# A change to a kernel

A Trainium2 kernel in raw Bass. Each change is traced through the code before it is run; then its result is given, and at the end why.

## The inputs

From the reference program:

~~~python
D_MODEL = 2048
BATCH = 1
SEQ = 256
DEPTH = 1
MIX_WIDTH = D_MODEL
HEAD_DIM = 128
ATTN_WIDTH = MIX_WIDTH // 2
ATTN_HEADS = ATTN_WIDTH // HEAD_DIM
POOL_WIDTH = MIX_WIDTH - ATTN_WIDTH
POOL_WINDOWS = (2, 4, 8, 16)
POOL_GROUPS = len(POOL_WINDOWS)
POOL_GROUP_WIDTH = POOL_WIDTH // POOL_GROUPS
IN_WIDTH = 3 * ATTN_WIDTH + POOL_WIDTH
MOBA_BLOCK = 256
MOBA_TOPK = 3
Q_CHUNK = 64
REL_BUCKETS = 32
REL_MAX_DIST = 1024
D_FF = 256 * ((8 * D_MODEL // 3 + 255) // 256)
CONV_WIDTH = 3
EPS = 1e-6
NEG = -1e30
DEPTH_2 = 2
N_META = 16
GRID_W = 64
EPS_2 = 1e-5
N_EVEN = (DEPTH_2 + 1) // 2
N_ODD = DEPTH_2 // 2
SSD_HEAD_DIM = 64
SSD_WIDTH = D_MODEL
SSD_HEADS = SSD_WIDTH // SSD_HEAD_DIM
SSD_GROUPS = 8
SSD_STATE = 128
SSD_GN = SSD_GROUPS * SSD_STATE
SSD_CONV = 5
SSD_CONV_CH = SSD_WIDTH + 2 * SSD_GN
CHUNK = 128
CONV_WIDTH_2 = D_MODEL
CONV_KERNEL = 31
IN_E = sum(IN_E_SIZES)
OUT_E = SSD_WIDTH + CONV_WIDTH_2
NA_HEAD_DIM = 64
NA_WIDTH = D_MODEL
NA_KH = 8
NA_KW = 16
def setup_inputs(seed=0):
    out = dict(first_inputs(seed))
    for name, value in second_inputs(seed + 1).items():
        if name != "x":
            out[name + "_2"] = value
    return out
def setup_inputs(seed=0):
    import zlib
    import numpy as np
    out = dict(_drawn_inputs(seed))
    spreads = {}
    factors = {'attn_norm_g': 3.832,
     'q_norm_g': 8.0,
     'k_norm_g': 8.0,
     'ffn_norm_g': 3.633,
     'conv_b': 7.642,
     'e_norm_g_2': 3.909,
     'e_conv_b_2': 3.938,
     'e_ssd_norm_g_2': 6.029,
     'e_dw_b_2': 8.0,
     'e_ln_g_2': 8.0,
     'e_ln_b_2': 8.0,
     'o_norm_g_2': 8.0,
     'o_rpb_2': 8.0,
     'final_norm_g_2': 22.183,
     'e_D_2': 64.0}
    for name, (base, spread) in spreads.items():
        noise = np.random.default_rng([zlib.crc32(name.encode()), seed]).standard_normal(out[name].shape)
        drawn = base * np.exp(spread * noise) if base else spread * noise
        out[name] = __import__('jax').numpy.asarray(drawn.astype(out[name].dtype))
    for name, factor in factors.items():
        out[name] = (out[name] * factor).astype(out[name].dtype)
    return out
~~~

## The kernel

This version passes the check below. Parts that the changes do not touch are left out, as marked.

~~~python
from contextlib import ExitStack
import concourse.bass as bass
import numpy as np
from concourse import mybir
P = 128
D = 2048
KT = D // P
META = 16
SEQ = 256
TOK = META + SEQ
HEADS = 8
FF = 5632
# ... lines 13 to 15 left out
LEAD = 3
EPS1, EPS2 = 1e-6, 1e-5
NEG = -1e30
# ... lines 19 to 24 stand in the diff
BF16 = mybir.dt.bfloat16
ALU = mybir.AluOpType
ACT = mybir.ActivationFunctionType
AX = mybir.AxisListType.X
ADD, SUB, MUL, MAX = ALU.add, ALU.subtract, ALU.mult, ALU.max
PHASES = {
    "pin": (4, 4, 2), "qkv": (4, 12, 6), "mix": (8, 4, 2), "up": (44, 4, 2), "down": (8, 12, 2),
    "dt": (1, 4, 1), "xbc": (1, 8, 4), "ssd": (3, 24, 12), "ssd6": (1, 12, 6), "ssd7": (1, 4, 2), "glu": (8, 12, 6), "outa": (4, 8, 4),
    "outb": (8, 4, 2), "na": (16, 8, 4), "naout": (8, 4, 2),
# ... lines 34 to 59 left out
    def at(self, per, extra):
        n = per * self.add + extra
        return self.pair * (2 * per) + n if not isinstance(self.pair, int) else 2 * per * self.pair + n
# ... lines 63 to 67 left out
def program(nc, io):
    ctx = ExitStack()
    with ctx:
        base = 16512
        arena = [base]
        def at(name, cols, dtype=F32, offset=None):
            size = 2 if dtype == BF16 else 4
            shape, n = [P, cols], cols * size
            if offset is None:
                offset = arena[0]
                arena[0] += -(-n // 32) * 32
            return nc.alloc_sbuf_tensor_at(name, shape, dtype, offset=offset)
# ... lines 80 to 86 left out
        Y2 = Y + FT * SEQ * 4
        arena[0] = Y2 + FT * SEQ * 4
        vec = at("vec", NVEC)
# ... lines 90 to 96 stand in the diff
        nv = at("nv", TOK)
        nt = at("nt", TOK)
        corr = at("corr", 64)
# ... lines 100 to 151 left out
        za = [nv, nt]
# ... lines 153 to 159 left out
        ars = at("ars", TOK, F32, w + 11008)
        lt = [at(f"lt{n}", TOK, F32, w + 12096 + n * 1088) for n in range(2)]
        lsq = at("lsq", 2 * TOK, F32, w + 15360)
# ... lines 163 to 178 stand in the diff
        result = at("result", KT * SEQ, F32, n0 + 20480)
        brow = nc.dram_tensor("bias_row", (HEADS, 384), F32, kind="Internal").ap()
        brows = nc.dram_tensor("bias_rows", (P, HEADS * 384), F32, kind="Internal").ap()
        arows = nc.dram_tensor("decay_rows", (64, TOK), F32, kind="Internal").ap()
        nrows = nc.dram_tensor("rpb_rows", (2 * NPAIR, 7, 64 * P), F32, kind="Internal").ap()
        bank = [ctx.enter_context(nc.psum_tensor(f"bank{n}", [P, 512], F32)) for n in range(8)]
# ... lines 185 to 191 left out
        def sem(name):
            if name not in sems:
                sems[name] = ctx.enter_context(nc.semaphore(name))
            return sems[name]
# ... lines 196 to 201 left out
        def tile(phase, i, k):
            return i * PHASES[phase][2] + (first(phase, 2) + k)
        def pbank(phase, k):
            return bank[(first(phase, 2) + k) % 2]
        def wait_chunk_done(eng, phase, i, j):
            eng.wait_ge(sem("chunk_done"), chunk(phase, i, j) + (1 + RING))
        def wait_lo(eng, phase, i, j):
            eng.wait_ge(sem("lo_done"), chunk(phase, i, j) + (1 + RING))
        class Chain:
# ... lines 211 to 215 left out
            def mark(self, ins):
                ins.then_inc(self.sem, 1)
                self.k += 1
# ... lines 219 to 223 left out
            def link(self, ins):
                self.mark(ins)
                self.wait()
# ... lines 227 to 230 left out
        def tok(t, k, i, per, off, n, wide=TOK):
# ... lines 232 to 234 left out
            return t[:, bass.ds(i * (per * wide) + (k * wide + off), n)]
        def vcol(name, k=0, i=0, per=0, rows=P):
            o = VECS[name][0] + k
            if isinstance(i, int):
                return vec[0:rows, o + per * i:o + per * i + 1]
            return vec[0:rows, bass.ds(i * per + o, 1)]
        def ncol(t, k, i, per, rows=P):
            if isinstance(i, int):
                return t[0:rows, k + per * i:k + per * i + 1]
            return t[0:rows, bass.ds(i * per + k, 1)]
# ... lines 245 to 249 left out
        def _(sp):
            def x_part(q):
                part = slice(q * 4 * TOK, (q + 1) * 4 * TOK)
                sp.dma_start(x[:, part], io["x_tok"][:, part]).then_inc(sem(f"x_in{q}"), 16)
            def load(phase, i, j, weights, tiles, k, off, width):
                s = j % RING
                sp.wait_ge(sem("lo_done"), chunk(phase, i, j) + 1)
# ... lines 257 to 259 left out
                sp.dma_start(raw[s][:, 0:width], src[:, off:off + width]).then_inc(sem(f"raw_in{s}"), 16)
            def stream(phase, weights, tiles, per_tile, width=CW, first_tile=0):
# ... lines 262 to 269 left out
                else:
                    with sp.Fori(0, n) as i:
# ... lines 272 to 275 left out
            sp.dma_start(vec[:, 0:NFIRST], io["vecs"][:, 0:NFIRST]).then_inc(sem("vec_in"), 16)
            sp.dma_start(raw[0][:, 0:CW // 2], io["w_p"][0][:, 0:CW // 2]).then_inc(sem("raw_first"), 16)
            x_part(0)
            sp.dma_start(raw[0][:, CW // 2:CW], io["w_p"][0][:, CW // 2:CW]).then_inc(sem("raw_in0"), 16)
# ... lines 280 to 282 left out
            sp.dma_start(onehot[0:33, :], io["c_onehot"][0:33, :]).then_inc(sem("onehot_in"), 16)
            for n in range(4, 10):
                pin_load(n)
            sp.dma_start(ident[:, :], io["c_ident"]).then_inc(sem("consts_in"), 16)
            sp.dma_start(corr[:, :], io["c_corr"]).then_inc(sem("consts_in"), 16)
            for n in range(10, 16):
                pin_load(n)
            for n in range(4):
                for j in range(12):
                    load("qkv", n, j, io["w_qkv"], 6, j // 2, (j % 2) * CW, CW)
                if n == 0:
                    sp.dma_start(vec[:, NFIRST:NVEC], io["vecs"][:, NFIRST:NVEC]).then_inc(sem("vec_in2"), 16)
                if n == 1:
                    for m in range(2):
                        sp.dma_start(poolw[m][:, :], io["w_pool"][m]).then_inc(sem("poolw_in"), 16)
                if n == 2:
                    sp.dma_start(tri[:, :].bitcast(F32), io["c_tri"]).then_inc(sem("mask_in"), 16)
                    sp.dma_start(cmask[:, :], io["c_cmask"]).then_inc(sem("mask_in"), 16)
            for n, half in enumerate((1, 0)):
                for j in range(4):
                    load("mix", n, j, io["w_mix"], 0, j, half * CW, CW)
            with sp.Fori(2, 8) as i:
                for j in range(4):
                    load("mix", i, j, io["w_mix"], 2, j // 2, (j % 2) * CW, CW)
            def rpb_row(n):
                src = bass.AP(tensor=io["rpb"].tensor, offset=(4 + n) * P,
                              ap=[[15 * P, 2 * NPAIR], [0, 64], [1, P]])
                sp.dma_start(nrows[:, n].rearrange("h (q n) -> h q n", q=64),
# ... lines 311 to 328 left out
            sp.wait_ge(sem("nrows_out"), 16 * 7)
            with sp.Fori(0, NPAIR) as i:
                for j in range(4):
                    load("na", i, j, io["w_na"], 4, j // 2, (j % 2) * CW, CW)
# ... lines 333 to 343 stand in the diff
                load("naout", n // 4, n % 4, io["w_naout"], 0, tile_, half * CW, CW)
            with sp.Fori(2, 8) as i:
                for j in range(4):
                    load("naout", i, j, io["w_naout"], 2, j // 2, (j % 2) * CW, CW)
            for n, (lo_, hi_) in enumerate(STORES):
                sp.wait_ge(sem("result_ready"), n + 1)
                o = slice(lo_ * SEQ, hi_ * SEQ)
                sp.dma_start(io["out"][:, o], result[:, o]).then_inc(sem("stored"), 16)
            sp.wait_ge(sem("stored"), 16 * len(STORES))
        @block.gpsimd
        def _(pool):
            pool.sem_inc(sem("btr_free"), 2)
            G = nc.gpsimd
# ... lines 357 to 359 left out
            gch.mark(G.memset(p3(praw, 0, 8, 0, META), 0.0))
            pool.wait_ge(sem("brow_ready"), 1)
            G.dma_start(brow[:, :], browt[0:HEADS, :]).then_inc(sem("brow_out"), 16)
            gch.mark(G.memset(p3(pa, 0, 8, 0, META), 0.0))
            pool.wait_ge(sem("brow_out"), 16)
            G.dma_start(brows[:, :], brow.rearrange("h n -> (h n)").unsqueeze(0).to_broadcast([P, HEADS * 384])
                        ).then_inc(sem("brows_out"), 16)
            gch.mark(G.memset(p3(pb, 2, 8, 0, META, 2), 0.0))
            pool.wait_ge(sem("brows_out"), 16)
            bt = btab[:, :].rearrange("p (h n) -> p h n", h=HEADS)
            G.dma_start(bt[:, :, 0:P], bass.AP(tensor=brows.tensor, offset=255, ap=[
                [HEADS * 384 - 1, P], [384, HEADS], [1, P]])).then_inc(sem("btab_in"), 16)
            G.dma_start(bt[:, :, P:384], bass.AP(tensor=brows.tensor, offset=127, ap=[
                [HEADS * 384 - 1, P], [384, HEADS], [1, SEQ]])).then_inc(sem("btab_in"), 16)
            def window(out, src, lo_, shift, so, ss):
                gch.link(G.tensor_tensor(p3(out, lo_, 8, META, TOK, so), p3(src, lo_, 8, META, TOK, ss),
                                         p3(src, lo_, 8, META - shift, TOK - shift, ss), ADD))
            def mixed(g, src, shift):
                w_ = 2 << g
                edge = p3(src, 2 * g, 2 * g + 2, META, 2 * META, shift)
                gch.link(G.tensor_tensor(
                    edge, edge, corr[:, META * g:META * g + META].unsqueeze(1).to_broadcast([P, 2, META]), MUL))
                mean_, p_ = p3(src, 2 * g, 2 * g + 2, META, TOK, shift), p3(praw, 2 * g, 2 * g + 2, META, TOK)
                gch.link(G.tensor_scalar(mean_, mean_, 1.0 / w_, None, MUL))
                G.tensor_tensor(p_, mean_, p_, SUB).then_inc(sem("mixed_ready"), 1)
# ... lines 385 to 396 left out
            def decay_rows(g, v):
                k, d = divmod(v, 2)
                row = arows[32 * d + 4 * g + 2 * k:32 * d + 4 * g + 2 * k + 2, :]
                row = row.rearrange("h n -> (h n)").unsqueeze(0).to_broadcast([P, 2 * TOK])
                G.dma_start(bc[v][:, :], row).then_inc(sem(f"bc_in{v}"), 16)
            def clamp(g, k):
# ... lines 403 to 405 left out
                for h in range(2):
                    for n, (rows, o, w_) in enumerate(SEGS):
                        c, t0 = n * 64 + 4 * g + 2 * k + h, h * TOK + FROM[0][n]
                        ins = G.tensor_scalar(ef[k][0:rows, h * DW + o:h * DW + o + w_], bc[2 * k][0:rows, t0:t0 + w_],
                                              acsr[0:rows, c:c + 1], 0.0, SUB, ALU.min)
                ins.then_inc(sem("clamped"), 1)
            pool.wait_ge(sem("dt_abs"), 1)
            for n in range(4):
                G.memset(pad5[n][:, 0:2], 0.0)
                ins = G.memset(pad5[n][:, TOK + 2:TOK + 4], 0.0)
            ins.then_inc(sem("edges_ready"), 1)
            for n in range(2):
                for h in range(2):
                    G.memset(ef[n][:, h * DW + 416:h * DW + 432], 0.0)
                    G.memset(eb[n][:, h * DW + 416:h * DW + 432], 0.0)
                ins = G.memset(xr[n][:, 2 * SEQ:3 * SEQ], 0.0)
            ins.then_inc(sem("borders_ready"), 1)
            pool.wait_ge(sem("acs_ready"), 1)
            G.dma_start(arows[:, :], acs[0:64, :]).then_inc(sem("acs_out"), 16)
# ... lines 425 to 448 left out
                    split("outa", i, j)
            with pool.Fori(0, 8) as i:
# ... lines 451 to 462 stand in the diff
            def table(n):
                nc.scalar.add_instruction(mybir.InstLoadActFuncSet(
# ... lines 465 to 468 left out
            A = nc.scalar
            ch = Chain(act, "act_steps")
            def split(phase, i, j, lead=LEAD):
# ... lines 472 to 474 left out
                A.copy(whi[s][:, :], raw[s][:, :]).then_inc(sem("hi_done"), 1)
            def evacuated(phase, i, k):
                act.wait_ge(sem("bank_free"), tile(phase, i, k) + 3)
            def gained(i, k):
                A.activation(tok(result, k, i, 2, 0, SEQ, SEQ), tok(x, k, i, 2, META, SEQ), ACT.Identity,
                             scale=vcol("g_final", k, i, 2)).then_inc(sem("gained"), 1)
            def square(src, k, n):
                act.wait_ge(sem("acc_done"), n + 1)
                A.activation(sq[:, k * TOK:k * TOK + TOK], src, ACT.Square).then_inc(sem("sq_done"), 1)
            def norm(n):
                act.wait_ge(sem("nv_ready"), n + 1)
                ch.link(A.activation(nt[:, :], nv[:, :], ACT.Ln))
                A.activation(nt[:, :], nt[:, :], ACT.Exp, scale=-0.5).then_inc(sem("r0_ready"), 1)
            def gate(out, src, func, ready, scale=1.0):
                A.activation(out, src, func, scale=scale).then_inc(sem(ready), 1)
            def residual(phase, ph):
                def body(i, last=False):
                    for j in range(PHASES[phase][1]):
                        if not (last and j >= PHASES[phase][1] - LEAD):
                            split(phase, i, j)
                        half = PHASES[phase][1] // 2
                        if j % half == half - 1:
                            k = j // half
# ... lines 498 to 509 left out
            def first_hi(j):
                act.wait_ge(sem(f"raw_in{j}"), 16)
                A.copy(whi[j][:, :], raw[j][:, :]).then_inc(sem("hi_done"), 1)
            def scaled_hi(q):
                act.wait_ge(sem(f"x_in{q}"), 16)
                for n in range(4 * q, 4 * q + 4):
                    A.activation(xh[:, n * TOK:n * TOK + TOK], x[:, n * TOK:n * TOK + TOK], ACT.Identity,
                                 scale=vcol("g_attn", n)).then_inc(sem("xh_ready"), 1)
            def squares(q):
                m = 4 * (q % 2) * TOK
                A.activation(xsq[q // 2][:, m:m + 4 * TOK], x[:, 4 * q * TOK:4 * (q + 1) * TOK],
                             ACT.Square).then_inc(sem("sq_done"), 4)
            act.wait_ge(sem("raw_first"), 16)
            A.copy(whi[0][:, 0:CW // 2], raw[0][:, 0:CW // 2]).then_inc(sem("hi_first"), 1)
# ... lines 524 to 526 left out
            A.copy(whi[0][:, CW // 2:CW], raw[0][:, CW // 2:CW]).then_inc(sem("hi_done"), 1)
# ... lines 528 to 547 left out
            def probs_out(h):
                act.wait_ge(sem("pt_done"), h)
                A.copy(pts[:, :], bank[5][:, 0:384]).then_inc(sem("pts_ready"), 1)
            def rsqrt(h):
                act.wait_ge(sem("vq_ready"), h)
                ch.link(A.activation(nq[:, :], vq[:, :], ACT.Ln))
                A.activation(nq[:, :], nq[:, :], ACT.Exp, scale=-0.5).then_inc(sem("r0q"), 1)
# ... lines 555 to 562 left out
            def qkv(i, before=True, pooled=False):
                for j in range(12):
# ... lines 565 to 569 left out
                    if jj == 4:
                        evacuated("qkv", i, 3 * m + 1)
                        A.activation(sqq[:, :], qk[:, :], ACT.Square).then_inc(sem("sqq_ready"), 1)
# ... lines 573 to 637 left out
            A.activation(dtb[0:64, :], dta[0:64, :], ACT.Exp, scale=-1.0).then_inc(sem("dt_exp"), 1)
# ... lines 639 to 741 left out
            for n, S in enumerate(slots(0)):
# ... lines 743 to 749 left out
            def glu(i, before):
                for j in range(12):
                    if before or j:
                        split("glu", i, j)
                    m, jj = divmod(j, 6)
# ... lines 755 to 771 left out
            def deviation(n):
                act.wait_ge(sem("ln_diff"), n + 1)
                act.wait_ge(sem("ln_acc"), n + 1)
                A.activation(lsq[:, n % 2 * TOK:n % 2 * TOK + TOK], uc[:, n * TOK:n * TOK + TOK],
                             ACT.Square).then_inc(sem("ln_sq"), 1)
            def swish(n):
                act.wait_ge(sem("lt_ready"), n + 1)
                A.activation(le[n % 2], lt[n % 2][:, :], ACT.Silu, bias=vcol("ln_b", n),
# ... lines 780 to 795 left out
            split("na", 0, 0)
            norm(5)
            ch.end()
            def nprobs(i, m):
                act.wait_ge(sem("nsc_ready"), i * 4 + (m - 3))
                A.activation(nsc[m][:, :], nsc[m][:, :], ACT.Exp, bias=nst[:, m:m + 1],
# ... lines 802 to 809 stand in the diff
                        split("na", i, j)
                    if attn and j in (1, 2):
                        nprobs(i, 2 * j - 2)
                        nprobs(i, 2 * j - 1)
                    if j == 4:
                        evacuated("na", i, 1)
# ... lines 816 to 820 left out
            na(0, False)
            with act.Fori(1, NPAIR) as i:
                na(i, True)
# ... lines 824 to 843 left out
        def _(pe):
            T = nc.tensor
            pe.sem_inc(sem("chunk_done"), RING)
            def halves(mh, ml, o, n):
                h, l = mh[:, o:o + n], ml[:, o:o + n]
                return bass.AP(tensor=h.tensor, offset=h.offset,
                               ap=[h.ap[0], [l.offset - h.offset, 2], [1, n]])
            def product(phase, i, j, k, mh, ml, kts, width, off, n, start, stop, to=None, done=True):
# ... lines 852 to 854 left out
                s, pb_ = j % RING, to if to else pbank(phase, k)
                out = pb_[:, 0:n]
                for n_, kt in enumerate(kts):
                    r, o = kt % (4 if phase == "dt" else 8), kt * width + off
                    wh, wl = whi[s][:, r * P:r * P + P], wlo[s][:, r * P:r * P + P]
                    head, last = start and n_ == 0, stop and n_ == len(kts) - 1
                    if phase in ("mix", "down", "naout"):
                        both = pb_[:, 0:2 * n].rearrange("p (t n) -> p t n", t=2)
                        if not last:
                            T.matmul(both, wh, halves(mh, ml, o, n), start=head, stop=False)
                        ins = T.matmul(out, wl, mh[:, o:o + n], start=False, stop=False)
                        if last:
                            ins = T.matmul(both, wh, halves(mh, ml, o, n), start=False, stop=True)
                        continue
                    T.matmul(out, wh, mh[:, o:o + n], start=head, stop=False)
                    T.matmul(out, wh, ml[:, o:o + n], start=False, stop=False)
                    ins = T.matmul(out, wl, mh[:, o:o + n], start=False, stop=last)
# ... lines 872 to 884 left out
            for kt in range(8):
                pe.wait_ge(sem("xs_ready"), kt + 1)
# ... lines 887 to 895 left out
            for j in (2, 3):
                for kt in range(8, 16):
                    pe.wait_ge(sem("xs_ready"), kt + 1)
# ... lines 899 to 1034 left out
            def similarity(S):
                pe.wait_ge(sem("cx_ready"), S.at(4, 2))
                b_, c_ = cx[S.add % 2][0], cx[S.add % 2][1]
# ... lines 1038 to 1098 left out
            for n, S in enumerate(slots(0)):
# ... lines 1100 to 1113 left out
            def outa(i, begin=False, spread=False):
                for j in range(8):
# ... lines 1116 to 1123 left out
                    if begin and j == 3:
                        pe.wait_ge(sem("lsum_ready"), 1)
                        T.matmul(mean, ones[:, :], lsum[:, :], start=True,
                                 stop=True).then_inc(sem("mean_done"), 1)
                    if spread and j == 3:
                        pe.wait_ge(sem("lacc_ready"), 1)
                        T.matmul(bank[2][:, 0:TOK], ones[:, :], lacc[:, :], start=True,
# ... lines 1131 to 1135 left out
            with pe.Fori(0, 8) as i:
                for j in range(4):
                    pe.wait_ge(sem("yb_ready"), 8 + 8 * (j % 2))
                    product("outb", i, j, j // 2, ybh, ybl, ktiles(j), TOK, 0, TOK, j % 2 == 0,
# ... lines 1140 to 1168 stand in the diff
                    k = j // 2
                    off, n = ((0, TOK), (META, SEQ), (META, SEQ), (0, TOK))[k]
                    if not attn and j < 2:
# ... lines 1172 to 1175 left out
                    stream_x("na", i, j, off, n)
                    if attn and j == 0:
                        nscores(i)
                    if attn and j == 4:
                        nturn(i)
# ... lines 1181 to 1189 stand in the diff
                na(i, True)
            def projecting(n, n_tile, kts, start=False, stop=False, done=True):
                product("naout", n // 4, n % 4, n_tile % 2, oh, ol, kts, SEQ, 0, SEQ, start, stop,
# ... lines 1193 to 1199 left out
            pe.wait_ge(sem("nvr_ready"), NPAIR)
# ... lines 1201 to 1225 left out
        def _(dve):
# ... lines 1227 to 1238 left out
            def freed(phase, i, k, ins):
                ins.then_inc(sem("bank_free"), 1)
                dve.wait_ge(sem("bank_free"), tile(phase, i, k) + 3)
            def scaled(phase, i, j, k, out, r, n=TOK, roff=0):
                wait_chunk_done(dve, phase, i, j)
                freed(phase, i, k, V.tensor_tensor(out, pbank(phase, k)[:, 0:n],
                                                   r[:, roff:roff + n], MUL))
# ... lines 1246 to 1252 left out
            def add_square(k, n):
                dve.wait_ge(sem("sq_done"), n + 1)
                dve.wait_ge(sem("acc_done"), n + 2)
                V.tensor_tensor(acc[:, :], acc[:, :], sq[:, k * TOK:k * TOK + TOK],
                                ADD).then_inc(sem("acc_done"), 1)
# ... lines 1258 to 1262 left out
            def norm_begin(n, e):
                dve.wait_ge(sem("ss_done"), n + 1)
                V.tensor_scalar(nv[:, :], bank[2][:, 0:TOK], 1.0 / D, e, MUL,
                                ADD).then_inc(sem("nv_ready"), 1)
# ... lines 1267 to 1302 left out
            a_, b_ = xsq[0], xsq[1]
# ... lines 1304 to 1312 left out
            V.tensor_tensor(acc[:, :], a_[:, 0:TOK], a_[:, TOK:2 * TOK], ADD).then_inc(sem("acc_done"), 16)
# ... lines 1314 to 1370 left out
            def variance(h):
                dve.wait_ge(sem("ssq_done"), h)
                V.tensor_scalar(vq[:, :], bank[2][:, :], 1.0 / P, EPS1, MUL,
                                ADD).then_inc(sem("vq_ready"), 1)
# ... lines 1375 to 1433 left out
            def residual(phase, ph, off, n, gain=None):
# ... lines 1435 to 1447 left out
                def body(i, last=False):
                    half = PHASES[phase][1] // 2
# ... lines 1450 to 1580 left out
            def turned(S):
# ... lines 1582 to 1723 left out
            with dve.Fori(0, 8) as i:
                ch.begin(i, 2 * (1 + TAPS + 1 + 1 + 1))
                for m in range(2):
# ... lines 1727 to 1731 left out
                    def tap(n):
# ... lines 1733 to 1744 left out
                        ch.mark(ins)
                    for n in range(16):
                        tap(n)
                    scaled("glu", i, 6 * m + 5, 3 * m + 2, zt[:, :], rs[0])
# ... lines 1749 to 1751 left out
                    ch.link(V.tensor_tensor(uct, tapped[0], c31[:, :], ADD))
                    ch.link(V.tensor_tensor(psum_l, psum_l, uct, ADD))
# ... lines 1754 to 1761 left out
            def summed(n):
                dve.wait_ge(sem("ln_sq"), n + 1)
                dve.wait_ge(sem("ln_acc"), n + 2)
                V.tensor_tensor(squares, squares, lsq[:, n % 2 * TOK:n % 2 * TOK + TOK],
                                ADD).then_inc(sem("ln_acc"), 1)
            def added(n):
                i, k = divmod(n, 4)
# ... lines 1769 to 1771 left out
                V.tensor_tensor(xt, xt, out, ADD).then_inc(sem("bank_free"), 1)
# ... lines 1773 to 1776 left out
            def branch(n):
# ... lines 1778 to 1780 left out
                y_, o = lt[n % 2][:, :], slice(n * TOK, n * TOK + TOK)
# ... lines 1782 to 1802 left out
            at_ = 0
            for n, upto in zip(range(5, 16), (1, 3, 5, 6, 8, 10, 11, 13, 14, 15, 16)):
                while at_ < upto:
                    branch(at_)
                    at_ += 1
                added(n)
            ch.end()
            residual("outb", 4, 0, TOK, "g_odd")
# ... lines 1811 to 1829 stand in the diff
                else:
                    ch.link(ins)
                V.tensor_reduce(nst[:, m:m + 1], nsc[m][:, :], AX, MAX,
                                negate=True).then_inc(sem("nsc_ready"), 1)
            def nsoft_out(i, m):
                dve.wait_ge(sem("nexp_done"), i * 4 + (m - 3))
# ... lines 1836 to 1848 stand in the diff
                    nsoft_in(i, 0)
                    nsoft_in(i, 1)
                split("na", i, 1)
# ... lines 1852 to 1858 stand in the diff
                    nsoft_out(i, 1)
                split("na", i, 3)
                scaled("na", i, 3, 1, nz[:, :], r1, SEQ, META)
                if attn:
                    nsoft_out(i, 2)
                    nsoft_out(i, 3)
                split("na", i, 4)
# ... lines 1866 to 1873 stand in the diff
                dve.wait_ge(sem("nez_ready"), i + 1)
# ... lines 1875 to 1885 stand in the diff
                ch.begin(i, 10, 1)
                na(i, True)
            ch.end(NPAIR - 1)
# ... lines 1889 to 1898 left out
            residual("naout", 5, META, SEQ)
            norm(6, rs[0], EPS2)
            ch.end()
            dve.wait_ge(sem("gained"), KT)
            for lo_, hi_ in STORES:
                part = result[:, lo_ * SEQ:hi_ * SEQ].rearrange("p (t n) -> p t n", n=SEQ)
                V.tensor_tensor(part, part, rs[0][:, META:TOK].unsqueeze(1).to_broadcast([P, hi_ - lo_, SEQ]),
                                MUL).then_inc(sem("result_ready"), 1)
def _tiles(w, order=None):
    k, n = w.shape
    t = w.reshape(k // P, P, n // P, P).transpose(2, 1, 0, 3)
    if order is not None:
        t = t[order]
    return np.ascontiguousarray(t).reshape(-1, P, k)
def _cols(a):
    if a.ndim == 1:
        return a.reshape(-1, P).T
    return a.reshape(a.shape[0], -1, P).transpose(2, 1, 0)
def _rows(a):
    out = np.zeros((P, a.shape[1]), a.dtype)
    out[:a.shape[0]] = a
    return out
def _layout(i):
    f = np.float32
    w_in, e_in, o_in = i["w_in"][0], i["e_w_in_2"][0], i["o_w_in_2"][0]
    w_up, n = i["w_up"][0], np.arange
    x_all = np.concatenate([i["meta_tokens_2"], i["x"][0]], axis=0)
    conv = np.concatenate([i["conv_w"][0], i["conv_b"]], axis=0)
    conv = _cols(conv).reshape(P, 2, FT, 4).transpose(0, 2, 1, 3)
    c5 = _cols(np.concatenate([i["e_conv_w_2"][0], i["e_conv_b_2"]], axis=0))
    by_group = np.stack([16 + n(8), 24 + n(8), 2 * n(8), 2 * n(8) + 1], axis=1)
    c5 = c5.reshape(P, 32, 6)[:, by_group.reshape(-1)]
    c31 = _cols(np.concatenate([i["e_dw_w_2"][0], i["e_dw_b_2"]], axis=0))
    rel = _rows(np.concatenate([i["rel_bias"].T, np.ones((1, HEADS), f)], axis=0))
    parts = {
# ... lines 1934 to 1939 left out
        "d_skip": _cols(np.repeat(i["e_D_2"][0], 64)),
# ... lines 1941 to 1943 left out
    vecs = np.concatenate([np.ascontiguousarray(parts[k]).reshape(P, -1) for k in VECS], axis=1)
# ... lines 1945 to 1947 left out
    w_dt = np.concatenate([e_in[:, at_dt:at_dt + 64], np.zeros((D, 64), f)], axis=1)
    glu = [_tiles(e_in[:, o:o + D]) for o in (g_, v_, z_b)]
    glu = np.stack(glu, axis=1).reshape(-1, P, D)
    xbc, z_a = _tiles(e_in[:, D:at_dt])[by_group], _tiles(e_in[:, :D]).reshape(8, 2, P, D)
    w_ssm = np.concatenate([xbc[0]] + [np.concatenate([z_a[s], xbc[s + 1]]) for s in range(7)] + [z_a[7]])
    w_up = np.stack([_tiles(w_up[:, :FF]), _tiles(w_up[:, FF:])], axis=1).reshape(-1, P, D)
    qkv = np.stack([8 * k + n(8) for k in range(3)], axis=1).reshape(-1)
    vzqk = np.stack([g * k + n(g) for k in (2, 3, 0, 1)], axis=1).reshape(-1)
    pool = i["pool_w"][0].reshape(2, 2, 2, P, SEQ).transpose(0, 3, 1, 2, 4).reshape(2, P, 4 * SEQ)
    dist = 255 - n(384)
    d = np.maximum(dist, 0)
    large = 16 + (np.log(np.maximum(d, 16).astype(f) / f(16)) / f(np.log(64.0)) * f(16)).astype(int)
    bucket = np.where(d < 16, d, np.minimum(large, 31))
    onehot = np.zeros((P, 384), f)
    onehot[bucket, n(384)] = dist >= 0
    onehot[32] = np.where(dist >= 0, 0, NEG)
    r, t_ = n(P)[:, None], n(TOK)[None, :]
    tri = np.concatenate([(t_[:, f:f + w_] - s_ - r) * q >= 0
                          for q, blocks, from_ in ((1, BLOCKS[0], FROM[0]), (-1, BLOCKS[1], FROM[1]))
                          for (_, _, w_), s_, f in zip(SEGS, blocks, from_)], axis=1).astype(int)
    bits = np.where(tri == 1, 0x3F80, 0).astype(np.uint16)
    col = n(64)
    start = np.clip(col - 8, 0, 48)
    inside = (col[None, :] >= start[:, None]) & (col[None, :] < start[:, None] + 16)
    t = n(META)
    corr = np.concatenate([w / np.minimum(t + 1, w) for w in (2, 4, 8, 16)])
    rpb = np.zeros((2 * NPAIR, 15, P), f)
    rpb[:, :, 48:79] = i["o_rpb_2"][0]
    return {
        "x_tok": np.ascontiguousarray(x_all.reshape(TOK, KT, P).transpose(2, 1, 0)).reshape(P, -1),
        "vecs": vecs, "rpb": rpb, "w_pool": pool,
        "w_p": _tiles(w_in, 24 + n(8)), "w_qkv": _tiles(w_in, qkv), "w_mix": _tiles(i["w_out"][0]), "w_up": w_up,
        "w_down": _tiles(i["w_down"][0]), "w_dt": _tiles(w_dt)[:1],
        "w_ssm": w_ssm, "w_glu": glu,
# ... lines 1982 to 1988 stand in the diff
    import concourse.bacc as bacc
    from concourse.bass_utils import run_bass_kernel_spmd
    nc = bacc.Bacc("TRN2", target_bir_lowering=False, num_devices=1)
    arrays = {k: np.ascontiguousarray(a) for k, a in
              _layout({k: np.asarray(a) for k, a in inputs.items()}).items()}
# ... lines 1994 to 1999 left out
    return np.ascontiguousarray(y.transpose(2, 1, 0)).reshape(1, SEQ, D)
~~~

## The check

Each version is built for the chip and then run in the instruction-level simulator with its race detector on. The run must end, and the outputs must be finite and agree with the reference within bounds. A version can fail by a data race, a semaphore race, a deadlock, NaN or inf, wrong values, a read of memory that it has not written, or a refusal by the build. The simulator fills memory that was never written with NaN and refuses most reads of bytes that still belong to an earlier tile. The race detector takes semaphore waits and drains, with what follows from them, as order. Queue order serves between TensorE's matmuls and transposes, except in the row-tile case below; on another engine it does not order a compute instruction's write after an earlier compute instruction's read, whatever the distance. It also counts as data races, when nothing orders them, two engines on one PSUM bank and 32-partition quadrant, reads included; two matmuls from different row tiles of one tiling mode into one bank and quadrant; and two Pool instructions in which different Q7 cores both read or both write the same 16 partitions, the cores being counted from each operand's start partition. A wait on an engine's compute instruction covers its earlier compute instructions. Most reads of SBUF or PSUM bytes last written under another tensor's name are refused, padding included.

## Change 1, to the kernel above

~~~diff
--- before.py
+++ after.py
@@ -19,6 +19,7 @@
 NPAIR = 16
 TAPS = 31
 BK = (P, P, TOK - 2 * P)
+NK, NR, NC = 176, 120, 40
 STORES = ((0, 4), (4, 8), (8, 12), (12, 14), (14, 16))
 F32 = mybir.dt.float32
 F32R = mybir.dt.float32r
@@ -90,7 +91,7 @@
         ident = at("ident", P)
         ones = at("ones", P)
         tri = at("tri", 2 * DW, BF16)
-        cmask = at("cmask", 384)
+        cmask = at("cmask", 4 * 2 * NC)
         rs = [at(f"rs{n}", TOK) for n in range(2)]
         sq = at("sq", 2 * TOK)
         acc = at("acc", TOK)
@@ -163,16 +164,16 @@
         ohl = at("ohl", 2 * KT * SEQ, F32R, Y)
         oh, ol = ohl[:, 0:KT * SEQ], ohl[:, KT * SEQ:2 * KT * SEQ]
         n0 = Y + 34816
-        btr = at("btr", 2 * 384, F32, n0)
-        btm = at("btm", 2 * 384, F32, n0 + 3072)
+        btr = at("btr", 2 * 192, F32, n0)
+        btm = at("btm", 4 * NK, F32, n0 + 3072)
         qt = at("qt", SEQ, F32, n0 + 6144)
-        kt_ = at("kt", TOK, F32, n0 + 7168)
-        nvt = at("nvt", TOK, F32, n0 + 8256)
+        kt_ = at("kt", TOK + 80, F32, n0 + 7168)
+        nvt = at("nvt", TOK + 80, F32, n0 + 1536)
         nz = at("nz", SEQ, F32, n0 + 9344)
         nzs = at("nzs", SEQ, F32, n0 + 10368)
-        nvr = at("nvr", 3 * P, F32, n0 + 11392)
-        nsc = [at(f"nsc{n}", TOK, F32, n0 + (12928, 14016, 36864, 37952)[n]) for n in range(4)]
-        nps = [at(f"nps{n}", 3 * SEQ, F32, n0 + (15104, 39040)[n]) for n in range(2)]
+        nvr = at("nvr", 4 * P, F32, n0 + 11392)
+        nsc = [at(f"nsc{n}", NK, F32, n0 + (13440, 14144, 36864, 37568)[n]) for n in range(4)]
+        nps = [at(f"nps{n}", 2 * SEQ, F32, n0 + (15104, 38272)[n]) for n in range(2)]
         nst = at("nst", 12, F32, n0 + 18176)
         nez = at("nez", SEQ, F32, n0 + 18240)
         no = at("no", SEQ, F32, n0 + 19264)
@@ -333,11 +334,11 @@
                 sp.wait_ge(sem("chunk_done"), chunk("na", 0, 0) + RING)
                 sp.wait_ge(sem("btr_free"), i * 2 + 2)
                 for h in range(2):
-                    for half in range(2):
-                        rows = nrows[bass.ds(i * 2 + h, 1), 1 - half:7 - half, 63:63 + 64 * (P - 1)]
-                        rows = rows.rearrange("a r (q n) -> q (a r) n", n=P - 1)[:, :, 0:64]
-                        sp.dma_start(btr[64 * half:64 * half + 64, 384 * h:384 * h + 384].rearrange(
-                            "q (r n) -> q r n", r=6), rows).then_inc(sem("btr_in"), 16)
+                    for r in range(4):
+                        rows = nrows[bass.ds(i * 2 + h, 1), 3 - r:7 - r, 55:55 + 32 * (P - 1)]
+                        rows = rows.rearrange("a r (c n) -> c (a r) n", n=P - 1)[:, :, 0:48]
+                        sp.dma_start(btr[32 * r:32 * r + 32, 192 * h:192 * h + 192].rearrange(
+                            "c (r n) -> c r n", r=4), rows).then_inc(sem("btr_in"), 16)
                 for j in range(4, 8):
                     load("na", i, j, io["w_na"], 4, j // 2, (j % 2) * CW, CW)
             for n, (tile_, half) in enumerate(((0, 0), (1, 0), (2, 0), (0, 1), (1, 1), (2, 1), (3, 0), (3, 1))):
@@ -451,12 +452,26 @@
                 for j in range(4):
                     split("outb", i, j)
             pool.wait_ge(sem("mask_in"), 32)
+            pool.wait_ge(sem("btr_in"), 128)
+            for h in range(2):
+                for b_ in range(2):
+                    o = (2 * h + b_) * NK + (NR, NR + NC)[b_]
+                    ins = G.memset(btm[:, o:o + META], 0.0)
+            ins.then_inc(sem("meta_ready"), 1)
+            pool.wait_ge(sem("meta_ready"), 1)
             with pool.Fori(0, NPAIR) as i:
-                pool.wait_ge(sem("btr_in"), i * 64 + 64)
+                pool.wait_ge(sem("btr_in"), i * 128 + 128)
                 pool.wait_ge(sem("btm_free"), i + 1)
                 for h in range(2):
-                    o = slice(384 * h, 384 * h + 384)
-                    ins = nc.gpsimd.tensor_tensor(btm[:, o], btr[:, o], cmask[:, :], ADD)
+                    raw_ = btr[:, 192 * h:192 * h + 192].rearrange("p (r n) -> p r n", r=4)
+                    for b_ in range(2):
+                        m_ = cmask[:, 4 * NC * b_:4 * NC * (b_ + 1)].rearrange("p (r n) -> p r n", r=4)
+                        from_, o = raw_[:, :, (8, 0)[b_]:(8, 0)[b_] + NC], (2 * h + b_) * NK
+                        if b_ == 0:
+                            G.tensor_tensor(btm[:, o + NR + META:o + NK], from_[:, 3, :], m_[:, 3, :], ADD)
+                        r_ = (3, 4)[b_]
+                        ins = G.tensor_tensor(btm[:, o:o + r_ * NC].rearrange("p (r n) -> p r n", r=r_),
+                                              from_[:, 0:r_, :], m_[:, 0:r_, :], ADD)
                     ins.then_inc(sem("btr_free"), 1)
         @block.scalar
         def _(act):
@@ -802,8 +817,9 @@
                              accum_out=nst[:, 4 + m:5 + m]).then_inc(sem("nexp_done"), 1)
             def nprobs_out(i, h):
                 act.wait_ge(sem("npt_done"), i * 2 + (h - 1))
-                A.copy(nps[h][:, 0:512], bank[3 + 2 * h][:, 0:512])
-                A.copy(nps[h][0:16, 512:768], bank[4 + 2 * h][0:16, 0:256]).then_inc(sem("nps_ready"), 1)
+                A.copy(nps[h][0:NR, 0:SEQ], bank[3 + 2 * h][0:NR, 0:SEQ])
+                A.copy(nps[h][0:NK - NR, SEQ:2 * SEQ], bank[3 + 2 * h][0:NK - NR, SEQ:2 * SEQ]
+                       ).then_inc(sem("nps_ready"), 1)
             def na(i, attn):
                 for j in range(8):
                     if attn or j:
@@ -1140,29 +1156,38 @@
                             j % 2 == 1)
             def nscores(i):
                 pe.wait_ge(sem("bank_free"), tile("na", i, 0) + 2)
-                for m in range(4):
-                    b_, h = divmod(m, 2)
-                    o = 64 * h
-                    T.matmul(bank[3 + m][:, 0:TOK], qt[o:o + 64, b_ * P:b_ * P + P], kt_[o:o + 64, :],
-                             start=True, stop=True).then_inc(sem("nscores_done"), 1)
+                for b_ in range(2):
+                    for part in range(2):
+                        for h in range(2):
+                            keys = kt_[64 * h:64 * h + 64, :]
+                            if part == 0:
+                                keys = keys[:, 0:192].rearrange("p (r n) -> p r n", r=3)[:, :, 24 * b_:24 * b_ + NC]
+                                out = bank[3 + 2 * b_ + h][:, 0:NR].rearrange("p (r n) -> p r n", r=3)
+                            else:
+                                keys, out = keys[:, 192 + 40 * b_:248 + 40 * b_], bank[3 + 2 * b_ + h][:, NR:NK]
+                            ins = T.matmul(out, qt[64 * h:64 * h + 64, b_ * P:b_ * P + P], keys,
+                                           start=True, stop=True)
+                            if part:
+                                ins.then_inc(sem("nscores_done"), 1)
             def nturn(i):
                 pe.wait_ge(sem("np_ready"), i * 4)
                 for h in range(2):
-                    turned, rest = bank[3 + 2 * h], bank[4 + 2 * h]
                     for b_ in range(2):
                         p_ = nsc[2 * b_ + h]
-                        T.transpose(turned[:, b_ * P:b_ * P + P], p_[:, 0:P], ident[:, :])
-                        T.transpose(turned[:, SEQ + b_ * P:SEQ + b_ * P + P], p_[:, P:2 * P], ident[:, :])
-                        ins = T.transpose(rest[0:16, b_ * P:b_ * P + P], p_[:, 2 * P:TOK], ident[:, :])
+                        T.transpose(bank[3 + 2 * h][0:NR, b_ * P:b_ * P + P], p_[:, 0:NR], ident[:, :])
+                        ins = T.transpose(bank[3 + 2 * h][0:NK - NR, SEQ + b_ * P:SEQ + b_ * P + P], p_[:, NR:NK],
+                                          ident[:, :])
                     ins.then_inc(sem("npt_done"), 1)
             def nvalues(i):
                 pe.wait_ge(sem("nps_ready"), i * 2)
                 pe.wait_ge(sem("nvr_ready"), i)
-                for n in range(3):
-                    for h in range(2):
-                        ins = T.matmul(bank[7][64 * h:64 * h + 64, 0:SEQ],
-                                       nvr[:, n * P + 64 * h:n * P + 64 * h + 64],
-                                       nps[h][:, n * SEQ:n * SEQ + SEQ], start=n == 0, stop=n == 2)
+                for b_ in range(2):
+                    for n, rows in enumerate((NR, NK - NR)):
+                        for h in range(2):
+                            c = (2 * b_ + n) * P + 64 * h
+                            ins = T.matmul(bank[7][64 * h:64 * h + 64, b_ * P:b_ * P + P], nvr[0:rows, c:c + 64],
+                                           nps[h][0:rows, n * SEQ + b_ * P:n * SEQ + b_ * P + P],
+                                           start=n == 0, stop=n == 1)
                 ins.then_inc(sem("npv_done"), 1)
             def na(i, attn):
                 for j in range(8):
@@ -1181,9 +1206,11 @@
                     if attn and j == 6:
                         nvalues(i)
                     if j == 6:
-                        for m in range(3):
-                            ins = T.transpose(bank[2][0:BK[m], m * P:m * P + P],
-                                              nvt[:, m * P:m * P + BK[m]], ident[:, :])
+                        for b_ in range(2):
+                            T.transpose(bank[2][0:NR, 2 * b_ * P:2 * b_ * P + P], nvt[:, b_ * NR:b_ * NR + NR],
+                                        ident[:, :])
+                            ins = T.transpose(bank[2][0:NK - NR, (2 * b_ + 1) * P:(2 * b_ + 2) * P],
+                                              nvt[:, 240 + 40 * b_:296 + 40 * b_], ident[:, :])
                         ins.then_inc(sem("nvt_done"), 1)
             na(0, False)
             with pe.Fori(1, NPAIR) as i:
@@ -1811,19 +1838,14 @@
             dve.wait_ge(sem("lo_done"), chunk("na", 0, 0) + (LEAD + RING))
             split("na", 0, 0)
             norm(5, rs[1], EPS2)
-            ch.link(V.memset(nps[0][:, 512:768], 0.0))
-            ch.link(V.memset(nps[1][:, 512:768], 0.0))
-            ch.link(V.memset(nvr[:, 2 * P:3 * P], 0.0))
             ch.end()
             def nsoft_in(i, m):
                 b_, h = divmod(m, 2)
                 dve.wait_ge(sem("nscores_done"), i * 4 + (m - 3))
                 if m == 0:
                     dve.wait_ge(sem("btr_free"), i * 2 + 2)
-                o = 384 * h + (P, 0)[b_]
-                V.tensor_copy(nsc[m][:, 0:META], bank[3 + m][:, 0:META])
-                ins = V.tensor_tensor(nsc[m][:, META:TOK], bank[3 + m][:, META:TOK],
-                                      btm[:, o:o + SEQ], ADD)
+                o = (2 * h + b_) * NK
+                ins = V.tensor_tensor(nsc[m][:, :], bank[3 + m][:, 0:NK], btm[:, o:o + NK], ADD)
                 if m == 3:
                     ins.then_inc(sem("btm_free"), 1)
                     dve.wait_ge(sem("btm_free"), i + 1)
@@ -1836,13 +1858,34 @@
                 ch.link(V.reciprocal(nst[:, 8 + m:9 + m], nst[:, 4 + m:5 + m]))
                 V.tensor_scalar(nsc[m][:, :], nsc[m][:, :], nst[:, 8 + m:9 + m], None,
                                 MUL).then_inc(sem("np_ready"), 1)
+            def by_rows(ap):
+                return ap.rearrange("p (r b c) -> p r b c", r=4, b=2)
+            def by_blocks(ap):
+                return ap.rearrange("p (b r c) -> p r b c", r=4, b=2)
             def pair_out(i):
                 dve.wait_ge(sem("npv_done"), i)
-                ch.link(V.scalar_tensor_tensor(out=no[:, :], in0=bank[7][:, 0:SEQ], scalar=0.5,
-                                               in1=nzs[:, :], op0=MUL, op1=MUL))
+                ch.link(V.scalar_tensor_tensor(out=by_rows(no[:, :]), in0=by_blocks(bank[7][:, 0:SEQ]), scalar=0.5,
+                                               in1=by_rows(nzs[:, :]), op0=MUL, op1=MUL))
                 o = slice((i - 1) * SEQ, i * SEQ) if isinstance(i, int) else bass.ds(i * SEQ - SEQ, SEQ)
                 both_of(no[:, :], oh[:, o], ol[:, o]).then_inc(sem("o_ready"), 1)
             r1 = rs[1]
+            def view(ap, dims):
+                return bass.AP(tensor=ap.tensor, offset=ap.offset, ap=[ap.ap[0]] + dims)
+            def keyed(i, j, k, to):
+                wait_chunk_done(dve, "na", i, j)
+                from_ = pbank("na", k)
+                if to is nvt:
+                    dims, at_ = [[24, 2], [64, 3], [1, NC]], 2 * NR
+                    V.tensor_tensor(to[:, 0:at_].rearrange("p (b r n) -> p b r n", b=2, r=3),
+                                    view(from_[:, META:TOK], dims), view(r1[:, META:TOK], dims), MUL)
+                else:
+                    at_ = 192
+                    V.tensor_tensor(to[:, 0:at_], from_[:, META:META + at_], r1[:, META:META + at_], MUL)
+                V.tensor_tensor(view(to[:, at_:at_ + META], [[80, 2], [1, META]]),
+                                from_[:, 0:META].unsqueeze(1).to_broadcast([P, 2, META]),
+                                r1[:, 0:META].unsqueeze(1).to_broadcast([P, 2, META]), MUL)
+                freed("na", i, k, V.tensor_tensor(to[:, at_ + META:at_ + META + 64], from_[:, 208:TOK],
+                                                  r1[:, 208:TOK], MUL))
             def na(i, attn):
                 if attn:
                     split("na", i, 0)
@@ -1852,7 +1895,7 @@
                 if attn:
                     nsoft_in(i, 2)
                     nsoft_in(i, 3)
-                scaled("na", i, 1, 0, nvt[:, :], r1)
+                keyed(i, 1, 0, nvt)
                 split("na", i, 2)
                 if attn:
                     nsoft_out(i, 0)
@@ -1866,8 +1909,8 @@
                 split("na", i, 5)
                 wait_chunk_done(dve, "na", i, 5)
                 freed("na", i, 2, V.scalar_tensor_tensor(
-                    out=qt[:, :], in0=pbank("na", 2)[:, 0:SEQ], scalar=0.125,
-                    in1=r1[:, META:TOK], op0=MUL, op1=MUL))
+                    out=by_blocks(qt[:, :]), in0=by_rows(pbank("na", 2)[:, 0:SEQ]), scalar=0.125,
+                    in1=by_rows(r1[:, META:TOK]), op0=MUL, op1=MUL))
                 split("na", i, 6)
                 if attn:
                     pair_out(i)
@@ -1875,11 +1918,12 @@
                 ch.link(V.scalar_tensor_tensor(out=nzs[:, :], in0=nez[:, :], scalar=1.0, in1=nz[:, :],
                                                op0=ADD, op1=MUL))
                 dve.wait_ge(sem("nvt_done"), i + 1)
-                V.tensor_copy(nvr[:, 0:2 * P], bank[2][:, 0:2 * P])
-                V.tensor_copy(nvr[0:16, 2 * P:3 * P], bank[2][0:16, 2 * P:3 * P]
-                              ).then_inc(sem("nvr_ready"), 1)
+                for n, rows in enumerate((NR, NK - NR)):
+                    ins = V.tensor_copy(nvr[0:rows, :].rearrange("p (b n c) -> p b n c", b=2, n=2)[:, :, n, :],
+                                        bank[2][0:rows, :].rearrange("p (b n c) -> p b n c", b=2, n=2)[:, :, n, :])
+                ins.then_inc(sem("nvr_ready"), 1)
                 split("na", i, 7)
-                scaled("na", i, 7, 3, kt_[:, :], r1)
+                keyed(i, 7, 3, kt_)
             na(0, False)
             ch.end()
             with dve.Fori(1, NPAIR) as i:
@@ -1982,7 +2026,8 @@
         "w_outa": _tiles(i["e_w_out_2"][0][:D]), "w_outb": _tiles(i["e_w_out_2"][0][D:]),
         "w_na": _tiles(o_in, vzqk), "w_naout": _tiles(i["o_w_out_2"][0]),
         "c_ident": np.eye(P, dtype=f), "c_tri": bits.view(f),
-        "c_cmask": np.tile(np.where(inside, 0, NEG).astype(f), (2, 6)),
+        "c_cmask": np.concatenate([np.tile(np.where(inside[32 * b:32 * b + 32, 24 * b:24 * b + NC], 0, NEG), (4, 4))
+                                   for b in range(2)], axis=1).astype(f),
         "c_corr": np.tile(corr.astype(f), (P, 1)), "c_onehot": onehot,
     }
 def kernel(**inputs):
~~~

### Trace

1. Hunks in order.
 - Constants `NK, NR, NC = 176, 120, 40`; `cmask` 384 to 320 columns.
 - SBUF layout: `btr`, `btm`, `kt_`, `nvt` (moved to n0+1536), `nvr`, `nsc`, `nps`.
 - SP: eight bias DMAs per pair into `btr`.
 - Pool: `btr_in` counts 128, new memsets and `meta_ready`, six adds per pair into `btm`.
 - ScalarE: `nprobs_out` reads banks 3 and 5 only.
 - TensorE: `nscores` (banks 3-6), `nturn` (3, 5), `nvalues` (7), value transposes (bank 2).
 - VectorE: three memsets removed, `nsoft_in` one add, new `keyed`, permuted `qt` and `no`, new `nvr` copies.
 - Host: new `c_cmask`.

2. Layout, bytes from n0. `btr` 0-1536; `nvt` 1536 + 352·4 = 2944; `btm` 3072 + 704·4 = 5888; `qt` 6144-7168; `kt_` 7168-8576; `nz` from 9344; `nvr` 11392-13440; `nsc` 13440, 14144 to 14848; `nps[0]` 15104-17152; `nst` 18176. `result` spans 20480-36864; `nsc` 36864, 37568 to 38272; `nps[1]` to 40320, short of the old 42112. No two live ranges meet.

3. Does `nvt` at its new place clobber an older reader? `keyed(0, 1, 0, nvt)` begins after chunk (na,0,1). The old `btr` held those bytes and its DMA waited only for `chunk("na", 0, 0) + RING`, which is earlier on the PE. The later write inherits that order.

4. Bias DMA. `nrows[h, n]` repeats rpb row 4+n 64 times, 128 apart. Address 55 + 127c + n is column 55 − c + n, that is, 63 + (n − 8 − c). For block 0 key column is n − 8, so n starts at 8; for block 1 query 32+c and key 24+n differ by the same amount, n from 0. The add uses `(8, 0)[b_]`. Extremes are 24 and 102, inside 0..127. Rows `3 - r:7 - r` give 4+3−r+r' = 7+r'−r, the centre at 7. Partition 32r+c matches the permuted queries below.

5. Are 40 columns enough? Starts are clip(col−8, 0, 48): block 0 reaches 23+15 = 38, block 1 runs 24..63. Both fit, and `c_cmask` slices `24 * b:24 * b + NC`, giving 128 × 320.

6. Semaphores. Eight DMAs × 16 = 128 per trip; Pool waits 128, 256, …, 2048. SP trip 1 waits `btr_free` 4, which needs both increments of Pool trip 0 over the initial 2, so no later trip can fill an earlier count. DVE at i=1 waits 4, at i=15 waits 32. `meta_ready` has one increment and one wait.

7. Meta memsets: columns 120..136 of each block-0 part and 160..176 of each block-1 part. The adds write 136..176 and 0..120, or 0..160, so all 176 are written and the zeros survive every trip. All start at partition 0, so each Q7 core keeps its partitions. The memset precedes the `btm_free` wait, whose first increment is on a line left out. It does follow `btr_in` 128, hence SP's `chunk_done` wait before the first pair.

8. `keyed` for `kt_`: 0..192 rows 0-2; meta at 192..208 and, by step 80, 272..288; row 3 at 208..272. `nscores` reads 192..248 (meta, columns 0-39) and 232..288 (columns 24-63, meta). This is `btm`'s order. For `nvt`: 240 packed columns, meta at 240 and 320, row 3 at 256..320; reads 240..296 and 280..336. All were written. The source view's last index is 24+128+39 = 191, in bounds. Each operand has at most three free dimensions and only one input is in PSUM, as the Trainium skill's PSUM page requires.

9. Could the PE reach `nvt` early? `freed` sits on the third operation, and reuse of that PSUM tile by a later product needs `bank_free`; the product's own wait is not printed. For `kt_`, `nscores` prints `tile("na", i, 0) + 2`, while `freed` for the preceding tile waits for the same value, (tile−1)+3. Rewriting `nvt` follows the DVE's `nvt_done` wait; rewriting `kt_` and `qt` follows `nscores_done`.

10. `nscores`: both parts start in one bank. The second `start` clears bits but leaves data, and nothing accumulates afterwards, so part 0 survives. Each bank sees only row tile h. The increment lands on part 1, after part 0 of the same tile. Totals are four per pair, m = 2b+h, as `nsoft_in` counts; the DVE reads a finished bank while others are written.

11. `nturn` needs `np_ready` i·4, so the DVE has drained banks 3-6. It fills 0..256 on 120 partitions and 256..512 on 56. ScalarE copies exactly those parts and `nvalues` reads exactly those rows, so removing the `nps` memsets exposes no unwritten byte. The next `nscores` follows `nvalues`' `nps_ready` wait on the PE.

12. `nvalues`: is K=120 followed by K=56 into one bank a conflict across row tiles? Both start at row 0, so the 56-row matmul lies on rows the first also uses; they are neither disjoint tiles nor different row tiles of one mode. Within a size, h changes only the column tile. Accumulation is b outermost: the start for b=1 clears bits of b=0 columns only after that group has ended.

13. `nvr`: copies take 120 rows of columns 0 and 256, then 56 rows of 128 and 384; `(2 * b_ + n) * P` reads the same. Overwriting is behind `npv_done` in `pair_out`. After the value transposes, bank 2 is refilled only after the PE waits for `nvr_ready`.

14. Permutations. `qt` goes to b·128 + 32r + c; bank 7 has that order, and `by_blocks` to `by_rows` restores r·64 + 32b + c for `no`, with `nzs` already natural.

15. Removed links. The three memset links lay before a `ch.end()` that remains. The per-trip links in `na` keep their number, so `ch.begin(i, 10, 1)` stays apt. Chain's body is left out, but `norm(6, …)` followed by `ch.end()` has the same form.

16. Forecast: no fault is found. The riskiest new accesses are the first `btm` memset, held by `pool.wait_ge(sem("btr_in"), 128)`, and the mixed-height accumulation in bank 7, which stays at row 0 in program order. The version should pass.

Verdict before the run: it passes the check (chance of passing: 84 in 100).

### Result

The version was refused by the build.

~~~text
AssertionError: scalar_tensor_tensor: out lowers to [[256, 128], [32, 4], [128, 2], [1, 32]], which has 3 free dimensions of more than one element; the compiler back end takes at most two besides the partition dimension (contiguous dimensions merge: slice or rearrange the operand so that they do, or issue one scalar_tensor_tensor per outer index) (the compiler back end: "ScalarTensorTensor instruction requires 2D or 3D inputs")
  line 2042, in kernel: program(nc, io)
  line 1252, in program: @block.vector
  line 1927, in _: na(0, False)
  line 1911, in na: freed("na", i, 2, V.scalar_tensor_tensor(
~~~

## Trying a fix

The build refuses the `qt` operation at line 1911. Its `out=by_blocks(qt[:, :])` lowers to partition [256, 128] and free dimensions [32, 4], [128, 2], [1, 32]: r, b, c. After c, r steps 32 but b intervenes with step 128, so nothing merges and three dimensions remain where `scalar_tensor_tensor` takes two. Change 1 set this off by permuting operands that were contiguous before. `pair_out` has the same slip in `in0=by_blocks(bank[7][:, 0:SEQ])`, not reached because `na(0, False)` skips it. A repair can cut each operation into forms of at most two free dimensions and keep the permutation. Fixing b does that: a block side becomes [1, 128], a row side [64, 4], [1, 32], with two instructions. Fixing r would need four. `freed` and `ch.link` stay single, on the second instruction.

~~~diff
--- before.py
+++ after.py
@@ -1865,6 +1865,9 @@
             def pair_out(i):
                 dve.wait_ge(sem("npv_done"), i)
-                ch.link(V.scalar_tensor_tensor(out=by_rows(no[:, :]), in0=by_blocks(bank[7][:, 0:SEQ]), scalar=0.5,
-                                               in1=by_rows(nzs[:, :]), op0=MUL, op1=MUL))
+                for b_ in range(2):
+                    ins = V.scalar_tensor_tensor(out=by_rows(no[:, :])[:, :, b_, :],
+                                                 in0=by_blocks(bank[7][:, 0:SEQ])[:, :, b_, :], scalar=0.5,
+                                                 in1=by_rows(nzs[:, :])[:, :, b_, :], op0=MUL, op1=MUL)
+                ch.link(ins)
                 o = slice((i - 1) * SEQ, i * SEQ) if isinstance(i, int) else bass.ds(i * SEQ - SEQ, SEQ)
                 both_of(no[:, :], oh[:, o], ol[:, o]).then_inc(sem("o_ready"), 1)
@@ -1909,7 +1912,10 @@
                 split("na", i, 5)
                 wait_chunk_done(dve, "na", i, 5)
-                freed("na", i, 2, V.scalar_tensor_tensor(
-                    out=by_blocks(qt[:, :]), in0=by_rows(pbank("na", 2)[:, 0:SEQ]), scalar=0.125,
-                    in1=by_rows(r1[:, META:TOK]), op0=MUL, op1=MUL))
+                for b_ in range(2):
+                    ins = V.scalar_tensor_tensor(
+                        out=by_blocks(qt[:, :])[:, :, b_, :],
+                        in0=by_rows(pbank("na", 2)[:, 0:SEQ])[:, :, b_, :], scalar=0.125,
+                        in1=by_rows(r1[:, META:TOK])[:, :, b_, :], op0=MUL, op1=MUL)
+                freed("na", i, 2, ins)
                 split("na", i, 6)
                 if attn:
~~~

Every operand of both operations now has at most two free dimensions, and the halves b = 0 and b = 1 together write all 256 columns in the same order. Semaphore and chain counts stay the same, since only the second half increments, and a wait on it covers the first. The refusal stopped the build before any simulation, so a race around the early `btm` memsets or the moved `nvt` could still show. That is the main doubt. Chance of passing: 79 in 100.

The patched version passed the check.

The patched version passed the check, though it was not run on a chip. The run confirms both calls in their halved form, but no run tested the `pair_out` hunk alone. The patch cures the fault for the check: permutation, product and semaphore counts stay, and no order is added. It gives up one instruction for two at each call. The doubts about the `btm` memsets and the moved `nvt` did not come true.

## Why change 1 failed

The deciding rule comes from the message: `scalar_tensor_tensor` takes operands of at most two free dimensions longer than one, after contiguous ones merge. Before the change nothing was at risk, because operands such as `out=qt[:, :]` and `in0=bank[7][:, 0:SEQ]` were each one contiguous run. `by_rows` over all 256 columns is in memory order and merges back to one run, so only the `by_blocks` operands broke the rule.

On a chip. The build refuses this version, so no program exists and nothing reaches a chip.

The trace in hindsight. Step 14 is where the fault was missed. Its index arithmetic is right, but it followed `by_blocks` and `by_rows` as arithmetic only, and never asked whether `scalar_tensor_tensor` takes the resulting pattern. Step 8 did count dimensions, "at most three free dimensions", but only for the operations of `keyed`.

The printed diff showed the shape: the old call had flat operands, and the new one has an operand with steps 32, 128 and 1. The two-dimension limit itself was first printed with the refusal. Step 16's forecast that the version should pass was therefore false. It ranked a memset and bank 7 as the riskiest accesses, and the patched version passed with both as they were. The permuted `qt` and `no` calls were not among them.

To carry over. When a change permutes an operand of `scalar_tensor_tensor`, lower each operand to step and count pairs, merge contiguous ones, and count the free dimensions left: more than two is refused, even though `tensor_tensor` accepts three in the patched version here.
